# A change to a kernel

A Trainium2 kernel in raw Bass. Each change is traced through the code before it is run; then its result is given, and at the end why.

## The inputs

From the reference program:

~~~python
D_MODEL = 1024
BATCH = 1
SEQ = 1024
DEPTH = 1
DEC_BATCH = 8
DEC_SEQ = 16
PAST_LEN = 256
CHUNK = 64
MIX_WIDTH = D_MODEL
M_HEADS = 4
R_HEADS = 4
M_WIDTH = MIX_WIDTH // 2
R_WIDTH = MIX_WIDTH - M_WIDTH
M_DH = M_WIDTH // M_HEADS
R_DH = R_WIDTH // R_HEADS
IN_WIDTH = 4 * M_WIDTH + 2 * M_HEADS + 4 * R_WIDTH
I_OFF = 4 * M_WIDTH
F_OFF = I_OFF + M_HEADS
ROPE_BASE = 10000.0
PEER_HEADS = 8
PEER_NKEYS = 128
PEER_NEXP = PEER_NKEYS * PEER_NKEYS
PEER_DQ = 256
PEER_TOPK = 16
PEER_BLOCK = 128
LN_EPS = 1e-5
HEAD_EPS = 1e-6
ALPHA = (2.0 * DEPTH) ** 0.25
BETA = (8.0 * DEPTH) ** -0.25
kernel_name = "hymba_mlstm_retention_peer_stream_step"
F32 = jnp.float32
_drawn_inputs = setup_inputs
def setup_inputs(seed: int = 0) -> dict:
    key = jax.random.key(seed)
    ks = jax.random.split(key, 24)
    nrm = lambda k, shp, s: jax.random.normal(k, shp, F32) * s
    D = D_MODEL
    b_in = nrm(ks[10], (DEPTH, IN_WIDTH), 0.02)
    b_in = b_in.at[:, F_OFF:F_OFF + M_HEADS].add(jnp.linspace(3.0, 6.0, M_HEADS))
    w_in = nrm(ks[9], (DEPTH, D, IN_WIDTH), D ** -0.5)
    vcols = jnp.zeros((IN_WIDTH,), F32).at[2 * M_WIDTH:3 * M_WIDTH].set(1.0)
    vcols = vcols.at[F_OFF + M_HEADS + 2 * R_WIDTH:F_OFF + M_HEADS + 3 * R_WIDTH].set(1.0)
    w_in = w_in * (1.0 + (BETA - 1.0) * vcols)
    return {
        "x_prompt": nrm(ks[0], (BATCH, SEQ, D), 1.0),
        "x_sample": nrm(ks[1], (DEC_BATCH, DEC_SEQ, D), 1.0),
        "c_prompt": nrm(ks[2], (BATCH, D), 1.0),
        "c_sample": nrm(ks[3], (DEC_BATCH, D), 1.0),
        "state_mlstm_C": nrm(ks[4], (DEPTH, DEC_BATCH, M_HEADS, M_DH, M_DH), 0.1),
        "state_mlstm_n": nrm(ks[5], (DEPTH, DEC_BATCH, M_HEADS, M_DH), 0.5),
        "state_mlstm_m": nrm(ks[6], (DEPTH, DEC_BATCH, M_HEADS), 0.5),
        "state_ret_S": nrm(ks[7], (DEPTH, DEC_BATCH, R_HEADS, R_DH, R_DH), 0.1),
        "w_ada": nrm(ks[8], (DEPTH, D, 6 * D), D ** -0.5),
        "b_ada": nrm(ks[11], (DEPTH, 6 * D), 0.02),
        "w_in": w_in,
        "b_in": b_in,
        "head_g": 1.0 + nrm(ks[12], (DEPTH, MIX_WIDTH), 0.02),
        "w_out": nrm(ks[13], (DEPTH, MIX_WIDTH, D), BETA * MIX_WIDTH ** -0.5),
        "ln1_g": 1.0 + nrm(ks[14], (DEPTH, D), 0.02),
        "ln1_b": nrm(ks[15], (DEPTH, D), 0.02),
        "w_pq": nrm(ks[16], (DEPTH, D, PEER_HEADS * PEER_DQ), D ** -0.5),
        "sub_keys": nrm(ks[17], (DEPTH, 2, PEER_NKEYS, PEER_DQ // 2), (PEER_DQ // 2) ** -0.5),
        "expert_u": nrm(ks[18], (DEPTH, PEER_NEXP, D), D ** -0.5),
        "expert_v": nrm(ks[19], (DEPTH, PEER_NEXP, D), BETA * PEER_HEADS ** -0.5),
        "ln2_g": 1.0 + nrm(ks[20], (DEPTH, D), 0.02),
        "ln2_b": nrm(ks[21], (DEPTH, D), 0.02),
    }
def setup_inputs(seed=0):
    import zlib
    import numpy as np
    out = dict(_drawn_inputs(seed))
    spreads = {}
    factors = {'head_g': 63.976, 'ln2_g': 24.513, 'ln2_b': 23.392}
    for name, (base, spread) in spreads.items():
        noise = np.random.default_rng([zlib.crc32(name.encode()), seed]).standard_normal(out[name].shape)
        drawn = base * np.exp(spread * noise) if base else spread * noise
        out[name] = __import__('jax').numpy.asarray(drawn.astype(out[name].dtype))
    for name, factor in factors.items():
        out[name] = (out[name] * factor).astype(out[name].dtype)
    return out
~~~

## The kernel

This version passes the check below. Parts that the changes do not touch are left out, as marked.

~~~python
from contextlib import ExitStack, contextmanager
import concourse.bass as bass
from concourse import mybir
F32 = mybir.dt.float32
U32 = mybir.dt.uint32
BF16 = mybir.dt.bfloat16
F32R = mybir.dt.float32r
ALU = mybir.AluOpType
ACT = mybir.ActivationFunctionType
AX = mybir.AxisListType.X
P = 128
D = 1024
KC = D // P
SEQ, SEQS, SLEN = 1024, 8, 16
NP = SEQ // P
NB = NP + 1
SB = NB - 1
NTOK = NB * P
H = 4
DH = 128
# ... lines 21 to 26 left out
LN_EPS = 1e-5
HEAD_EPS = 1e-6
# ... lines 29 to 38 left out
TD = ND * P
# ... lines 40 to 49 left out
def constants(np):
# ... lines 51 to 60 left out
    last = np.zeros((128, 128))
# ... lines 62 to 84 left out
class Order:
    def __init__(self, eng):
        self.eng, self.sem = eng, OWN[eng.engine]
        self.restart()
    def link(self, ins):
        self.n += 1
        ins.then_inc(self.sem, 1)
        self.eng.wait_ge(self.sem, self.n)
    def restart(self):
        self.eng.sem_clear(self.sem)
        self.n = 0
def alone(eng):
    eng.sem_inc(TICK[eng.engine], 1)
TICK, OWN = {}, {}
@contextmanager
def semaphores(nc, tag=""):
    taken = []
    def sem(name):
        taken.append(nc.alloc_semaphore(name=tag + name))
        return taken[-1]
    yield sem
    nc.clear_and_free_semaphores(taken)
    nc.all_engine_barrier()
def build(nc, a, o):
    with ExitStack() as top:
        def own_sem(name):
            return top.enter_context(nc.semaphore(name))
        def dram(name, shape):
            return nc.dram_tensor(name, shape, F32).ap()
        for eng in (nc.scalar, nc.vector, nc.gpsimd):
            TICK[eng.engine] = own_sem(f"tick_{len(TICK)}")
        for eng in (nc.vector, nc.gpsimd):
            OWN[eng.engine] = own_sem(f"order_{len(OWN)}")
        mod_d = dram("mod_d", [9, 6 * D])
        x1_d = dram("x1_d", [NTOK, D])
        h2_d = dram("h2_d", [NTOK, D])
        gath_d = dram("gath_d", [NG * P, D])
        y_d = dram("y_d", [NTOK, 2 * H, DH])
        weight_d = dram("weight_d", [NK, NK, TD])
        cst = top.enter_context(nc.sbuf_tensor("cst", [P, NLATE], F32))
        ones = top.enter_context(nc.sbuf_tensor("ones", [P, P], F32))
        def const(name, lo=0, n=None):
            at, w = CAT[name]
            src, at = (cst, at) if at < NLATE else (cst_mix[0], at - NLATE)
            return src[:, at + lo:at + (w if n is None else lo + n)]
        cst_mix = []
# ... lines 131 to 153 stand in the diff
            experts, gates = keep("experts", [P, NG, SLOTS], U32), keep("gates", [P, NG, SLOTS])
            with ExitStack() as front:
                h2T_hi = front.enter_context(nc.sbuf_tensor("h2T_hi", [P, KC, TD], F32R))
                ub = front.enter_context(nc.sbuf_tensor("ub", [P, 2, KC, P], F32))
                uhi = front.enter_context(nc.sbuf_tensor("uhi", [P, 2, KC, P], F32R))
                ulo = front.enter_context(nc.sbuf_tensor("ulo", [P, 2, KC, P], F32R))
                vhi = front.enter_context(nc.sbuf_tensor("vhi", [P, GS, D], F32R))
                w = front.enter_context(nc.sbuf_tensor("w", [P, 2, TD], F32))
            with ExitStack() as front:
                x1_tail = front.enter_context(nc.sbuf_tensor("x1_tail", [P, ND, D], F32))
                front.enter_context(nc.sbuf_tensor("under_ub", [P, 2, KC, P], F32))
                rows_tail = front.enter_context(nc.sbuf_tensor("rows_tail", [P, 4, D], F32))
# ... lines 166 to 169 left out
            with nc.sbuf_tensor("h2T", [P, KC, TD + P], F32) as h2T:
# ... lines 171 to 174 left out
            first = First(sem, h2T_hi, ub, uhi)
            routed = routing_phase(nc, block, a, sem, h2_d, weight_d, const, h2T, experts, gates, arena, w_stored, first, out,
                                   wq, keysT)
            acc = arena[:, 8 * D:(8 + ND - 1) * D].rearrange("p (t d) -> p t d", d=D)
            vres = [late.enter_context(nc.psum_tensor(f"vr{i}", [P, D], F32)) for i in range(2)]
            expert_phase(nc, block, a, o, sem, mod_d, x1_d, h2_d, gath_d, weight_d, const, h2T, (h2T_hi, h2T_lo), experts,
# ... lines 181 to 183 left out
def load_mod_rows(eng, dst, mod_d, part, b, done):
    cols = slice(part * D, (part + 1) * D)
    if b < NP:
        eng.dma_start(dst, mod_d[0, cols].partition_broadcast(P)).then_inc(done, 16 * SEQS)
    else:
        for s in range(SEQS):
            eng.dma_start(dst[s * SLEN:(s + 1) * SLEN, :],
                          mod_d[1 + s, cols].partition_broadcast(SLEN)).then_inc(done, 16)
WCOL = 512
NQ, QROWS = 4, 32
QCOL = WCOL // NQ
NCB = 6 * D // WCOL
FIRST = 2 * D // WCOL
class Modulation:
    def __init__(self, nc, a, sem, mod_d, wa, cT, rows):
        self.a, self.mod_d, self.wa, self.cT = a, mod_d, wa, cT
        self.NBUF = wa.shape[1]
        self.b9, self.out = rows
        self.loaded = [sem(f"m_w{i}") for i in range(self.NBUF)]
# ... lines 203 to 215 stand in the diff
        r = c % self.NBUF
        if k0 == 0:
            pe.wait_ge(self.loaded[r], 16 * (NQ + 1) * (c // self.NBUF + 1))
            if c >= 2:
                pe.wait_ge(self.taken, c - 1)
        for k in range(k0, k1):
            for j in range(NQ):
                mm = pe.matmul(bank[QROWS * j:QROWS * (j + 1), :], self.cT[:, k, :],
                               self.wa[:, r, k, j * QCOL:(j + 1) * QCOL], start=(k == 0), stop=(k == KC - 1))
        if k1 == KC:
            mm.then_inc(self.prod_done, 1)
    def take(self, dve, c, bank):
        one = 1.0 if c * WCOL // D in (1, 4) else 0.0
        dve.wait_ge(self.prod_done, c + 1)
        if 2 <= c < FIRST + 2:
            dve.wait_ge(self.turned, c - 1)
        elif c >= FIRST + 2:
            dve.wait_ge(self.stored[c % 2], 16 * NQ * ((c - FIRST) // 2))
# ... lines 234 to 238 left out
    def store(self, pool, c):
        pool.wait_ge(self.taken, c + 1)
        for j in range(NQ):
            at = c * WCOL + j * QCOL
            pool.dma_start(self.mod_d[:, at:at + QCOL], self.out[QROWS * j:QROWS * j + 9, c % 2, :]
                           ).then_inc(self.stored[c % 2], 16)
    def all_stored(self, eng, n):
        for i in range(2):
            eng.wait_ge(self.stored[i], 16 * NQ * len(range(FIRST + i, n, 2)))
class Mix:
    def __init__(self, nc, ctx, sem, W, W_parts, hgc):
        def sb(name, shape):
            return ctx.enter_context(nc.sbuf_tensor(name, shape, F32))
        def parts(name, shape):
            return ctx.enter_context(nc.sbuf_tensor(name, shape, F32R))
        self.hT_hi, self.hT_lo = parts("hT_hi", [P, KC, NTOK]), parts("hT_lo", [P, KC, NTOK])
        self.G = {n: sb("g_" + n, [P, NB, H]) for n in
                  ("i", "f", "lf", "b", "a", "R", "mp", "M", "bE", "ME", "nM", "inter", "dec", "wend", "floor", "t")}
        self.decS = sb("decS", [P, SEQS, H])
        self.W = W
        self.Whi, self.Wlo, self.hgc = W_parts[0:1], W_parts[1:2], hgc
        self.w_in, self.b_in = sem("c_w"), [sem(f"c_b{i}") for i in range(2)]
        self.state_stored = [sem("c_st0"), sem("c_st1")]
        self.w_hi, self.w_lo, self.hg_in = sem("c_whi"), sem("c_wlo"), sem("c_hg")
# ... lines 263 to 267 left out
    def load_bias(self, sp, a, hd):
        if hd < 2 * H:
            sp.dma_start(self.bh[:, hd % 2, :, :], a["b_heads"][hd].partition_broadcast(P)).then_inc(self.b_in[hd % 2], 16)
    def split_hi(self, act, hd, k):
        if k == 0:
            act.wait_ge(self.w_in, 16 * (hd + 1))
            if hd == 2 * H:
                act.wait_ge(self.hg_in, 16)
        scale = 1.0 if hd < 2 * H else self.hgc[:, k:k + 1]
        act.activation(self.Whi[hd % 2][:, k, :], self.W[:, k, :], ACT.Copy, scale=scale).then_inc(self.w_hi, 1)
    def split_lo(self, dve, hd, k):
        dve.wait_ge(self.w_hi, KC * hd + k + 1)
        dst, hi = self.Wlo[hd % 2][:, k, :], self.Whi[hd % 2][:, k, :].bitcast(F32)
# ... lines 281 to 290 left out
def mixer_banks(nc, ctx, tag=""):
    def ps(name, shape):
        return ctx.enter_context(nc.psum_tensor(tag + name, shape, F32))
# ... lines 294 to 297 left out
def norm_gate_phase(nc, a, o, sem, cT, cst, cst_mix, ones, const, mix, md):
# ... lines 299 to 301 left out
    with ExitStack() as ctx:
        def sb(name, shape):
            return ctx.enter_context(nc.sbuf_tensor(name, shape, F32))
# ... lines 305 to 312 left out
        with ExitStack() as c2:
            def sb2(name, shape):
                return c2.enter_context(nc.sbuf_tensor(name, shape, F32))
# ... lines 316 to 319 left out
            st, mv, sd, rs = sb2("st", [P, 2, 2, 6]), sb2("mv", [P, 2, 2]), sb2("sd", [P, 2, 1]), sb2("rs", [P, 2, 1])
# ... lines 321 to 330 left out
            block = c2.enter_context(nc.Block())
# ... lines 332 to 360 left out
            def _(act):
                act.wait_ge(c_in, 16)
                act.activation(e[:, :, :], cT[:, :, 0:9], ACT.Exp, scale=-1.0).then_inc(exp_done, 1)
# ... lines 364 to 368 left out
                for b in range(NB):
                    act.wait_ge(var_ready, b + 1)
                    act.activation(sd[:, b % 2, :], mv[:, b % 2, 1:2], ACT.Sqrt).then_inc(sd_ready, 1)
# ... lines 372 to 374 left out
                act.wait_ge(md.turned, FIRST)
                act.activation(modT[:, :, :], modT_ps, ACT.Copy).then_inc(mT_ready, 1)
                for n, (lo, hi) in enumerate(GROUP + ((NP * P, NTOK),)):
                    for k in range(KC):
                        act.wait_ge(f_done, KC * n + k + 1)
                        act.activation(hT_hi[:, k, lo:hi], hTf[:, k, lo:hi], ACT.Copy).then_inc(hi_done, 1)
                for j in range(3):
                    act.wait_ge(gT_ps, 1 + j // 2)
                    rows, n = slice(QROWS * j, QROWS * j + 2 * H), P if j == 2 else 4 * P
                    act.activation(gT[rows, 0:n], in_ps[rows, 0:n], ACT.Copy).then_inc(gT_done, 1)
# ... lines 385 to 467 left out
        with ExitStack() as c2:
# ... lines 469 to 474 left out
            bm_ready, end_ps, args_ready, exps_ready, y_ready, y_ps, m_stored = (
# ... lines 476 to 480 left out
            block = c2.enter_context(nc.Block())
# ... lines 482 to 502 left out
            def _(pe):
# ... lines 504 to 516 left out
                for b in range(NB):
# ... lines 518 to 520 left out
                    pe.matmul(rows[b % 2], ones[:, :], diag[:, b % 2, :, :], start=True, stop=True).then_inc(row_ps, 1)
# ... lines 522 to 525 left out
                pe.matmul(ends[:, SB, :], const("last", P, P), bR[:, SB, :], start=True, stop=True).then_inc(end_ps, 1)
                pieces(PER * 4)
                pe.wait_ge(y_ready, 1)
# ... lines 529 to 531 left out
            def _(act):
# ... lines 533 to 535 left out
                act.activation(g["t"], g["t"], ACT.Ln, bias=1.0).then_inc(ln_ready, 1)
# ... lines 537 to 543 left out
            def _(dve):
# ... lines 545 to 547 left out
                for lo, name in ((0, "i"), (H, "f")):
                    part = [P, 2, 4, H]
                    bias = bg[:, lo:lo + H]
# ... lines 551 to 599 left out
                dve.tensor_scalar(g["floor"], g["floor"], -1.0, None, ALU.mult).then_inc(args_ready, 1)
                dve.wait_ge(exps_ready, 1)
                dve.tensor_scalar(g["wend"], g["wend"], KSCALE, None, ALU.mult)
                dve.tensor_tensor(Y[:, :, :], const("seqfirst").unsqueeze(2).broadcast_to([P, SEQS, H]),
                                  G["dec"][:, SB, :].unsqueeze(1).broadcast_to([P, SEQS, H]), ALU.mult
                                  ).then_inc(y_ready, 1)
# ... lines 606 to 612 stand in the diff
    SPLITS = {2: (0, 1), 3: (2, 3), 4: (4, 5), 5: (6, 7)}
    VW = DH + 1
    STEPS = [(hd, b) for hd in range(2 * H) for b in range(NB)]
    CHUNKS = ((0, 3), (3, 6), (6, 8))
    with ExitStack() as c2:
        def sb2(name, shape):
            return c2.enter_context(nc.sbuf_tensor(name, shape, F32))
        zps, qk_ps, m_ps, s_ps, in_ps, xo_ps, kv_ps = mixer_banks(nc, c2)
        bh = mix.bh = sb2("bh", [P, 2, 4, DH])
        for parts, name in ((mix.Whi, "Whi1"), (mix.Wlo, "Wlo1")):
            parts.append(c2.enter_context(nc.sbuf_tensor(name, [P, KC, 4 * DH], F32R)))
        yr, gt, hs, st = sb2("y_r", [P, 2, DH]), sb2("gt", [P, 2, DH]), sb2("hs", [P, DH]), sb2("h_st", [P, 6])
        tanh_done, gate_ready, y_st = sem("c_tanh"), sem("c_gate"), [sem(f"c_y{i}") for i in range(2)]
# ... lines 626 to 641 left out
        z_done, z_taken, z_ready = sem("c_z"), sem("c_zt"), sem("c_zr")
# ... lines 643 to 646 left out
        y_ready, tab_in = sem("c_yr"), sem("c_tab")
        tab = mix.tab = sb2("tab", [P, NCONST - NKEEP])
        kw_ready, stored = sem("c_kw"), mix.state_stored
        zeroed = sem("c_zero")
        def flat(bank):
            return bank[:, :, :].rearrange("p a b -> p (a b)")
        def states_by(hd):
            return sum(32 if x < H else 16 for x in range(hd % 2, hd + 1, 2))
        def stored_by(hd):
# ... lines 656 to 662 stand in the diff
                hh, grp, h = hd % 2, hd // H, hd % H
                if hd == 0:
                    mix.load_bias(sp, a, 0)
                    sp.dma_start(tab[:, :], a["consts"][:, NKEEP:NCONST]).then_inc(tab_in, 16)
                if hd == 1:
                    sp.dma_start(mix.hgc[:, :], a["hg_cols"]).then_inc(mix.hg_in, 16)
                mix.load_head(sp, a, hd + 1)
                mix.load_bias(sp, a, hd + 1)
                if hd >= 2:
                    sp.wait_ge(stored[hh], stored_by(hd - 2))
                src = a["state_ret_S"] if grp else a["state_mlstm_C"]
                sp.dma_start(Cs[:, hh, :, 0:DH], src[0, :, h, :, :].rearrange("b d e -> d b e")
                             ).then_inc(cs_in[hh], 16)
                if not grp:
                    sp.dma_start(Cs[:, hh, :, DH:VW],
                                 a["state_mlstm_n"][0, :, h, :].rearrange("b d -> d b").unsqueeze(2),
# ... lines 679 to 695 stand in the diff
                    pool.wait_ge(c_ready, n + 1)
                    pool.dma_start((S_p if grp else C_p)[0, 0, h, :, :], C[:, hh, 0:DH]).then_inc(stored[hh], 16)
                    if not grp:
                        pool.dma_start(n_p[0, 0, h, :].unsqueeze(1), C[:, hh, DH:VW],
                                       allow_slow_non_contiguous=True).then_inc(stored[hh], 16)
                elif b == SB:
                    pool.wait_ge(c_ready, n + 1)
                    pool.dma_start((S_s if grp else C_s)[0, :, h, :, :].rearrange("b d e -> d b e"),
                                   Cs[:, hh, :, 0:DH]).then_inc(stored[hh], 16)
                    if not grp:
                        pool.dma_start(n_s[0, :, h, :].rearrange("b d -> d b").unsqueeze(2),
                                       Cs[:, hh, :, DH:VW], allow_slow_non_contiguous=True).then_inc(stored[hh], 16)
            mix.states_stored = [(stored[hd % 2], stored_by(hd)) for hd in (2 * H - 2, 2 * H - 1)]
        @block.tensor
        def _(pe):
            def project(n, k0, k1):
# ... lines 712 to 714 left out
                if k0 == 0:
                    if b == 0:
                        pe.wait_ge(mix.w_lo, KC * (hd + 1))
                    if n >= 2:
                        pe.wait_ge(z_taken, n - 1)
                cols = slice(b * P, (b + 1) * P)
# ... lines 721 to 724 left out
                if k1 == KC:
                    mm.then_inc(z_done, 1)
            def queries(n):
# ... lines 728 to 731 left out
                else:
                    pe.wait_ge(z_taken, n + 1)
# ... lines 734 to 786 left out
        def _(act):
            act.wait_ge(zeroed, 3)
            for n, (hd, b) in enumerate(STEPS):
# ... lines 790 to 792 left out
                if b == SB:
                    for s in range(SEQS):
                        act.activation(qTs[:, s, s * SLEN:(s + 1) * SLEN], qk_ps[:, 0, s * SLEN:(s + 1) * SLEN],
                                       ACT.Copy)
                act.activation(qT[:, :, :], qk_ps[:, 0:2, :], ACT.Copy).then_inc(qk_copied, 1)
                if not grp:
                    act.wait_ge(mrow_done, n + 1)
                    act.activation(dm[:, :], m_ps[:, 0, :], ACT.Exp, bias=G["a"][:, b, h:h + 1]).then_inc(dm_ready, 1)
                if n >= 2:
                    act.wait_ge(y_ready, n - 1)
                if grp:
                    act.activation(gt[:, pb, :], zc[:, pb, 2 * DH:3 * DH], ACT.Silu).then_inc(gate_ready, 1)
                else:
# ... lines 806 to 811 stand in the diff
                scale = const("interR", H * (b == SB), H)[:, h:h + 1] if grp else G["inter"][:, b, h:h + 1]
                act.activation(xo[:, 0:vw], xo_ps[:, 0:vw], ACT.Copy, scale=scale).then_inc(inter_ready, 1)
                if b in SPLITS:
                    if b == 2 and hd:
                        act.wait_ge(z_done, NB * hd)
                    for k in SPLITS[b]:
                        mix.split_hi(act, hd + 1, k)
        @block.vector
        def _(dve):
            own = Order(dve)
            dve.wait_ge(zeroed, 3)
            def prepare(n):
# ... lines 824 to 827 left out
                if b == 0:
                    if hd >= 2:
                        dve.wait_ge(stored[hh], stored_by(hd - 2))
                    own.link(dve.memset(C[:, hh, :], 0.0))
                dve.wait_ge(z_done, n + 1)
                if b == 0:
                    dve.wait_ge(mix.b_in[hh], 16 * (hd // 2 + 1))
                    if hd == H:
                        dve.wait_ge(tab_in, 16)
                dve.tensor_tensor(zc[:, pb, 0:4 * DH].rearrange("p (c d) -> p c d", c=4), zps[pb][:, :, :],
                                  bh[:, hh, :, :], ALU.add).then_inc(z_taken, 1)
                dve.wait_ge(z_taken, n + 1)
# ... lines 840 to 876 left out
            def close(n):
# ... lines 878 to 895 left out
                else:
                    dve.wait_ge(cs_in[hh], states_by(hd))
                    for bank, (lo, hi) in zip((kv_ps[:, :], flat(m_ps), flat(s_ps)), CHUNKS):
                        for s in range(lo, hi):
                            dc = const("decR", H, H)[:, h:h + 1] if grp else decS[:, s, h:h + 1]
                            ins = dve.scalar_tensor_tensor(Cs[:, hh, s, 0:vw], Cs[:, hh, s, 0:vw], dc,
                                                           bank[:, (s - lo) * vw:(s - lo + 1) * vw], ALU.mult, ALU.add)
                    ins.then_inc(c_ready, 1)
                own.link(dve.bn_stats(st[:, :], hs[:, :]))
                own.link(dve.bn_aggr(hstat[:, b, hd, :], st[:, :]))
                dve.wait_ge(gate_ready, n + 1)
                if n >= 2:
                    dve.wait_ge(y_st[pb], 16 * (n // 2))
                dve.scalar_tensor_tensor(yr[:, pb, :], hs[:, :], hstat[:, b, hd, 0:1], gt[:, pb, :], ALU.subtract, ALU.mult
                                         ).then_inc(y_ready, 1)
            prepare(0)
            for n in range(len(STEPS)):
                middle(n)
# ... lines 914 to 951 stand in the diff
        def _(sp):
# ... lines 953 to 963 stand in the diff
                if b >= 2:
                    sp.wait_ge(x1_ready, b - 1)
                sp.dma_start(xb[:, b % 2, :], x_block(a, b)).then_inc(x_in[b % 2], 16)
                if b == 0:
                    for dst, src in ((l1g, "ln1_g"), (l1b, "ln1_b")):
                        sp.dma_start(dst[:, :], a[src][0].partition_broadcast(P)).then_inc(l1_in, 16)
                if b + 2 < NB:
                    load_block(b + 2)
                if b in LAST:
                    sp.wait_ge(md.stored[LAST[b] % 2], 16 * NQ * ((LAST[b] - FIRST) // 2))
                    md.load(sp, LAST[b])
                if b == 1:
                    sp.wait_ge(rows_in, 16 * 2 * SEQS)
                    for dst, part in ((g1, 2), (sh2, 3)):
                        load_mod_rows(sp, dst[:, 1, :], mod_d, part, SB, rows_in)
                    md.all_stored(sp, SCALE[-1] + 1)
                    load_mod_rows(sp, sc2[:, 0, :], mod_d, 4, 0, sc_in)
# ... lines 981 to 988 stand in the diff
                rows = slice(b * P, (b + 1) * P)
                pool.wait_ge(h2_ready, b + 1)
                pool.dma_start(x1_d[rows, :], x1[:, b % 2, :]).then_inc(stored[b % 2], 16)
                pool.dma_start(h2_d[rows, :], h2[:, b % 2, :]).then_inc(stored[b % 2], 16)
                if b - 2 in LAST:
                    md.store(pool, LAST[b - 2])
            pool.wait_ge(stored[0], 32 * (NB // 2 + 1))
            pool.wait_ge(stored[1], 32 * (NB // 2))
            md.all_stored(pool, NCB)
        @block.scalar
        def _(act):
# ... lines 1000 to 1010 stand in the diff
                    act.wait_ge(o_done, b - 1)
# ... lines 1012 to 1035 stand in the diff
            def turn(b):
                pe.wait_ge(y_ready, b + 1)
                if b:
                    pe.wait_ge(lo_done, b)
# ... lines 1040 to 1045 stand in the diff
                    turn(b + 1)
                pe.wait_ge(lo_done, b + 1)
                if b >= 2:
                    pe.wait_ge(x1_ready, b - 1)
                for c in range(2):
                    if b == 0 and c == 1:
                        for m in SCALE:
                            md.product(pe, m, mps[m % 2][:, 0:QCOL])
                        turn(1)
                        pe.wait_ge(mix.w_lo, KC * (2 * H + 2))
                    for k in range(KC):
                        for i, (x, w) in enumerate(((yT_hi, mix.Whi), (yT_hi, mix.Wlo), (yT_lo, mix.Whi))):
                            mm = pe.matmul(ops[b % 2][:, c * 512:(c + 1) * 512], x[:, b % 2, k, :], w[c][:, k, :],
                                           start=(k == 0 and i == 0), stop=(k == KC - 1 and i == 2))
                mm.then_inc(o_done, 1)
# ... lines 1061 to 1063 left out
        def _(dve):
# ... lines 1065 to 1073 left out
            def normalise(n, dst, src, scale, shift):
                dve.wait_ge(var_ready, n)
                own.link(dve.scalar_tensor_tensor(dst, src, mv2[:, 0:1], scale, ALU.subtract, ALU.mult))
                dve.wait_ge(sd_ready, n)
                own.link(dve.reciprocal(sd2[:, :], sd2[:, :]))
                return dve.scalar_tensor_tensor(dst, dst, sd2[:, :], shift, ALU.mult, ALU.add)
            def low(b):
                dve.wait_ge(hi_done, b + 1)
                for i in range(2):
# ... lines 1083 to 1092 stand in the diff
                md.take(dve, m, mps[m % 2][:, 0:QCOL])
            low(1)
            for done, n in mix.states_stored:
                dve.wait_ge(done, n)
            for b in range(NB):
                xv, hv, r = x1[:, b % 2, :], h2[:, b % 2, :], b // NP
                if b >= 2:
                    dve.wait_ge(stored[b % 2], 32 * (b // 2))
                dve.wait_ge(rows_in, 16 * (2 if b < NP else 4) * SEQS)
                dve.wait_ge(o_done, b + 1)
                own.link(dve.tensor_tensor(hv, ops[b % 2][:, :], g1[:, r, :], ALU.mult))
                dve.wait_ge(x_in[b % 2], 16 * (b // 2 + 1))
                ins = dve.scalar_tensor_tensor(hv, xb[:, b % 2, :], ALPHA, hv, ALU.mult, ALU.add)
                ins.then_inc(x1_ready, 1)
                dve.wait_ge(x1_ready, b + 1)
# ... lines 1108 to 1110 left out
                own.link(normalise(n1, xv, hv, l1g[:, :], l1b[:, :]))
                n2 = stats(xv)
                if b + 2 < NB:
                    low(b + 2)
                if b == 0:
                    dve.wait_ge(sc_in, 16 * 2 * SEQS)
                normalise(n2, hv, xv, sc2[:, r, :], sh2[:, r, :]).then_inc(h2_ready, 1)
# ... lines 1118 to 1127 stand in the diff
class Routed:
    def __init__(self, s_free, over):
        self.s_free, self.over = s_free, over
RING, HT, GS = 8, TD // 2, 4
class First:
    def __init__(self, sem, h2T_hi, ub, uhi):
        self.h2T_hi, self.ub, self.uhi = h2T_hi, ub, uhi
        self.u_in, self.h2_in = [sem(f"x_u{i}") for i in range(2)], sem("x_h2")
        self.hi_done, self.u_hi = sem("x_hi"), sem("x_uhi")
        self.landed, self.experts_ready = [sem(f"x_l{i}") for i in range(RING)], sem("x_er")
# ... lines 1138 to 1140 left out
def load_gathered_h2(eng, h2, h2_d, gb, done):
    eng.dma_start(h2, h2_d[TD + gb * P:TD + (gb + 1) * P, :].rearrange("t (k p) -> t k p", p=P)).then_inc(done, 16)
def routing_phase(nc, block, a, sem, h2_d, weight_d, const, h2T, experts, gates, arena, w_stored, first, out, wq, keysT):
    ident, iota = const("ident"), const("iota")
    QUADS = P // 4
    NPT, NH = 3, 4
    with ExitStack() as ctx:
        def sb(name, shape, dt=F32):
            return ctx.enter_context(nc.sbuf_tensor(name, shape, dt))
# ... lines 1150 to 1177 left out
        blk_in, h2T_ps, h2T_done, q_ps, q_done, s_ps, s_free = (
# ... lines 1179 to 1187 left out
        def quads(b, q):
            lo, n = dealt(b - 1), dealt(b) - dealt(b - 1)
            first = QP + 1 if b == 1 else 0
            at, all_ = max(q - first, 0), QUADS - first
            return range(lo + n * at // all_, lo + n * (at + (q >= first)) // all_)
# ... lines 1193 to 1197 left out
        QN = 5
        S0 = Q0 + -(-HC * KC // QN)
        PACE = 6
        QP = 4
        @block.sync
# ... lines 1203 to 1212 stand in the diff
                             ).then_inc(w_first[hc], 16)
            for j in range(1, 4):
                cols = slice(4 * j * P, 4 * (j + 1) * P)
                sp.dma_start(wq[:, :, cols], a["w_pq"][0, :, cols].rearrange("(k p) n -> p k n", p=P)
                             ).then_inc(w_in_[j], 16)
            if NB > 1:
                out.all_rows_stored(sp)
                sp.wait_ge(h2T_ps, 1)
                sp.dma_start(h2[:, :], h2_d[1 * P:(1 + 1) * P, :]).then_inc(blk_in, 16)
            def body(b, slot, dense):
                if b + 2 < NB:
                    at = (b + 2) * P
                    sp.wait_ge(h2T_ps, b + 2)
                    sp.dma_start(h2[:, :], h2_d[at:at + P, :]).then_inc(blk_in, 16)
                if b == NB - 1:
                    sp.wait_ge(q_ps, 4 * NB)
                    load_gathered_h2(sp, h2T[:, :, TD:TD + P], h2_d, 0, first.h2_in)
                    for n in range(2):
                        sp.dma_start(first.ub[:, n, :, :], a["expert_uT"][n]).then_inc(first.u_in[n], 16)
# ... lines 1232 to 1240 left out
        def _(pe):
            def front(b, slot, q):
                if q == 0:
                    pe.wait_ge(blk_in, 16 * b + 16)
# ... lines 1245 to 1269 left out
            def scores(g):
                if g == 0:
                    pe.wait_ge(out.x1_ready, NB)
# ... lines 1273 to 1323 left out
        def _(act):
            def front(b, slot, q):
# ... lines 1326 to 1330 left out
                for j in range(4):
# ... lines 1332 to 1334 left out
                    act.activation(qT[:, 4 * j:4 * j + 4, :], qps[j % 2][:, :, :], ACT.Copy).then_inc(q_done, 1)
            act.wait_ge(kT_ps, 1)
            act.activation(keysT[:, :, :], qps[0][:, 0:2, :], ACT.Copy).then_inc(kT_done, 1)
            act.wait_ge(out.x1_ready, NB)
# ... lines 1339 to 1347 left out
            def body(b, slot, dense):
                for q in range(QUADS):
                    if q == 1 and slot is not None:
                        front(b + 1, slot, q)
                    if q == QP and 1 <= b <= ND:
                        assert b <= NPT or dealt(b - 1) >= QUADS * (b - NPT)
                        act.wait_ge(pickT_ps, b)
                        act.activation(pickT[:, (b - 1) % NPT, :, :], qps[1][:, 0:3, :], ACT.Copy).then_inc(pickT_done, 1)
                    for n in quads(b, q):
# ... lines 1357 to 1364 left out
                        act.activation(stage[:, half, :, at:at + 4].rearrange("j i t -> j t i"),
                                       wps[n % 2][:, :, :], ACT.Copy).then_inc(w_done, 1)
# ... lines 1367 to 1372 left out
            act.activation(first.h2T_hi[:, :, 0:HT], h2T[:, :, 0:HT], ACT.Copy).then_inc(first.hi_done, 1)
            act.wait_ge(first.u_in[0], 16)
            act.activation(first.uhi[:, 0, :, :], first.ub[:, 0, :, :], ACT.Copy).then_inc(first.u_hi, 1)
            act.activation(first.h2T_hi[:, :, HT:TD], h2T[:, :, HT:TD], ACT.Copy).then_inc(first.hi_done, 1)
# ... lines 1377 to 1530 left out
def expert_phase(nc, block, a, o, sem, mod_d, x1_d, h2_d, gath_d, weight_d, const, h2T, h2T_parts, experts, gates, acc, vres,
                 arena, w_stored, x1_tail, rows_tail, first, routed, ulo, vhi, w):
    GROUPS = NK // GS
# ... lines 1534 to 1541 left out
    for n in range(NK):
        last = gone_by[-1] if n else 0
# ... lines 1544 to 1548 left out
    with ExitStack() as ctx:
        def sb(name, shape, dt=F32):
            return ctx.enter_context(nc.sbuf_tensor(name, shape, dt))
# ... lines 1552 to 1561 left out
        vps = [ctx.enter_context(nc.psum_tensor(f"v5{i}", [P, 512], F32)) for i in range(2)]
# ... lines 1563 to 1570 left out
        LAST = GROUPS - 1
# ... lines 1572 to 1576 left out
        eps, st = sb("f_eps", [P, 1]), sb("f_st", [P, 2, 2, 6])
# ... lines 1578 to 1586 left out
        res_done, eps_ready, t_ready, var_ready, sd_ready = sem("f_res"), sem("f_eps"), sem("f_t"), sem("f_var"), sem("f_sd")
        h_ready, s_ready, y_ready, y_stored = sem("f_h"), sem("f_s"), sem("f_y"), sem("f_st")
# ... lines 1589 to 1684 left out
        def _(pe):
            def act_product(n):
                pe.wait_ge(u_hi, n + 1)
                for c in range(2):
# ... lines 1689 to 1692 left out
                    cols = slice(c * HT, (c + 1) * HT)
# ... lines 1694 to 1702 left out
            def v_product(g, half):
                for kind, u in HALF[half]:
                    if kind == "rot":
                        t, h = ROT[u]
                        at = NR * g + u
                        out, first = vps[at % 2][:, :], True
                        if at >= 2:
                            pe.wait_ge(v_taken, at - 1)
                    else:
                        t, h = RES[u]
                        out, first = vres[t][:, h * 512:(h + 1) * 512], g == 0
# ... lines 1714 to 1792 left out
        def _(dve):
# ... lines 1794 to 1833 left out
            def multiply(n, c):
                cols = slice(c * HT, (c + 1) * HT)
# ... lines 1836 to 1852 left out
            for c in range(2):
                cols = slice(c * HT, (c + 1) * HT)
# ... lines 1855 to 1859 left out
            for n in range(NK):
                g, s = divmod(n, GS)
                taken = g and s < 2
                first, more = at[0], gone_by[n] - at[0]
# ... lines 1864 to 1958 left out
~~~

## The check

Each version is built for the chip and then run in the instruction-level simulator with its race detector on. The run must end, and the outputs must be finite and agree with the reference within bounds. A version can fail by a data race, a semaphore race, a deadlock, NaN or inf, wrong values, a read of memory that it has not written, or a refusal by the build. The simulator fills memory that was never written with NaN and refuses most reads of bytes that still belong to an earlier tile.

## Change 1, to the kernel above

~~~diff
--- before.py
+++ after.py
@@ -131,23 +131,30 @@
         sem = top.enter_context(semaphores(nc))
         whole = top.enter_context(ExitStack())
         with ExitStack() as mid:
+            eps = mid.enter_context(nc.sbuf_tensor("eps", [P, 2], F32))
+            hrs = mid.enter_context(nc.sbuf_tensor("hrs", [P, NB, 2 * H], F32))
             cst_mix.append(mid.enter_context(nc.sbuf_tensor("cst_mix", [P, NKEEP - NLATE], F32)))
             cT = mid.enter_context(nc.sbuf_tensor("cT", [P, KC, QROWS], F32))
             hstat = mid.enter_context(nc.sbuf_tensor("hstat", [P, NB, 2 * H, 2], F32))
             hgc = mid.enter_context(nc.sbuf_tensor("hgc", [P, KC], F32))
             W = mid.enter_context(nc.sbuf_tensor("W", [P, KC, 4 * DH], F32))
             W_parts = [mid.enter_context(nc.sbuf_tensor(name, [P, KC, 4 * DH], F32R)) for name in ("Whi0", "Wlo0")]
+            with ExitStack() as front:
+                wa_o = front.enter_context(nc.sbuf_tensor("wa_o", [P, 2, KC, WCOL], F32))
+                yb = front.enter_context(nc.sbuf_tensor("yb", [P, NY, 2 * H, DH], F32))
             with ExitStack() as ctx:
                 mix = Mix(nc, ctx, sem, W, W_parts, hgc)
-                early = ctx.enter_context(semaphores(nc))
                 with ExitStack() as first:
+                    early = first.enter_context(semaphores(nc))
                     wa = first.enter_context(nc.sbuf_tensor("wa", [P, 2, KC, WCOL], F32))
                     rows = [first.enter_context(nc.sbuf_tensor(name, [P, 2, QCOL], F32)) for name in ("b9", "mod")]
                     md = Modulation(nc, a, sem, mod_d, wa, cT, rows)
                     norm_gate_phase(nc, a, o, early, cT, cst, cst_mix[0], ones, const, mix, md)
-                heads_phase(nc, a, o, early, ones, const, mix, y_d, hstat)
-            block = whole.enter_context(nc.Block())
-            out = output_phase(nc, block, a, sem, mod_d, x1_d, h2_d, y_d, hstat, const, md, mix)
+                md.wa = wa_o
+                ahead = Ahead(sem, md, yb, eps, hrs, hstat, y_d)
+                block = whole.enter_context(nc.Block())
+                heads_phase(nc, block, a, o, sem, ones, const, mix, y_d, hstat, ahead)
+            out = output_phase(nc, block, a, sem, mod_d, x1_d, h2_d, const, md, mix, ahead)
         with ExitStack() as late:
             def keep(name, shape, dt=F32):
                 return late.enter_context(nc.sbuf_tensor(name, shape, dt))
@@ -203,13 +210,18 @@
         self.prod_done, self.taken = sem("m_prod"), sem("m_taken")
         self.stored, self.turned = [sem(f"m_st{i}") for i in range(2)], sem("m_turn")
     def load(self, sp, c):
-        r, cols = c % self.NBUF, slice(c * WCOL, (c + 1) * WCOL)
         if c >= self.NBUF:
             sp.wait_ge(self.taken, c - self.NBUF + 1)
+        self.load_bias(sp, c)
+        self.load_weights(sp, c)
+    def load_bias(self, sp, c):
+        r = c % self.NBUF
         for j in range(NQ):
             at = c * WCOL + j * QCOL
             sp.dma_start(self.b9[QROWS * j:QROWS * (j + 1), r, :],
                          self.a["b_ada"][0, at:at + QCOL].partition_broadcast(QROWS)).then_inc(self.loaded[r], 16)
+    def load_weights(self, sp, c):
+        r, cols = c % self.NBUF, slice(c * WCOL, (c + 1) * WCOL)
         sp.dma_start(self.wa[:, r, :, :], self.a["w_ada"][0, :, cols].rearrange("(k p) n -> p k n", p=P)
                      ).then_inc(self.loaded[r], 16)
     def product(self, pe, c, bank, k0=0, k1=KC):
@@ -606,7 +618,46 @@
                 md.take(dve, MOD[3], mod_bank(MOD[3]))
                 dve.wait_ge(y_ps, 1)
                 own.link(dve.tensor_copy(decS[:, :, :].rearrange("p b h -> p (b h)"), yps))
-def heads_phase(nc, a, o, sem, ones, const, mix, y_d, hstat):
+NY = 3
+SCALE, LAST = (NCB - 4, NCB - 3), {2: NCB - 2, 4: NCB - 1}
+class Ahead:
+    EARLY = NB - 2
+    def __init__(self, sem, md, yb, eps, rs, hstat, y_d):
+        self.md, self.yb, self.eps, self.rs, self.hstat, self.y_d = md, yb, eps, rs, hstat, y_d
+        self.blk_in, self.y_scaled = [sem(f"d_yb{i}") for i in range(NY)], sem("d_y")
+        self.eps_ready, self.root_ready, self.rs_ready = sem("d_eps"), sem("d_root"), sem("d_rs")
+    def heads(self, steps, z_done, z_taken, y_ready, y_st):
+        self.steps, self.z_done, self.z_taken, self.y_ready, self.y_st = steps, z_done, z_taken, y_ready, y_st
+    def load_block(self, sp, b):
+        last = self.steps - NB + b
+        for i in range(2):
+            sp.wait_ge(self.y_st[i], 16 * len(range(i, last + 1, 2)))
+        sp.dma_start(self.yb[:, b % NY, :, :], self.y_d[b * P:(b + 1) * P, :, :]).then_inc(self.blk_in[b % NY], 16)
+    def all_y_stored(self, eng):
+        for i in range(2):
+            eng.wait_ge(self.y_st[i], 16 * len(range(i, self.steps, 2)))
+    def begin(self, sp):
+        sp.wait_ge(self.z_done, self.steps)
+        self.load_block(sp, 0)
+        self.load_block(sp, 1)
+        for c in SCALE:
+            self.md.load_weights(sp, c)
+    def roots(self, act, lo, hi):
+        act.wait_ge(self.eps_ready, 2)
+        act.wait_ge(self.y_ready, self.steps - NB + hi)
+        act.activation(self.rs[:, lo:hi, :], self.hstat[:, lo:hi, :, 1], ACT.Sqrt, bias=self.eps[:, 0:1]
+                       ).then_inc(self.root_ready, 1)
+    def inverses(self, dve, own, lo, hi, n):
+        dve.wait_ge(self.root_ready, n)
+        own.link(dve.reciprocal(self.rs[:, lo:hi, :], self.rs[:, lo:hi, :]))
+        dve.tensor_scalar(self.rs[:, lo:hi, 0:H], self.rs[:, lo:hi, 0:H], 0.5, None, ALU.mult).then_inc(self.rs_ready, 1)
+    def scale_y(self, act, b):
+        act.wait_ge(self.rs_ready, 1 if b < self.EARLY else 2)
+        act.wait_ge(self.blk_in[b % NY], 16 * (b // NY + 1))
+        for h in range(2 * H):
+            ins = act.activation(self.yb[:, b % NY, h, :], self.yb[:, b % NY, h, :], ACT.Copy, scale=self.rs[:, b, h:h + 1])
+        ins.then_inc(self.y_scaled, 1)
+def heads_phase(nc, block, a, o, sem, ones, const, mix, y_d, hstat, ahead):
     _, _, C_p, n_p, _, S_p, C_s, n_s, _, S_s = o
     ident = const("ident")
     G, decS, table = mix.G, mix.decS, mix.table
@@ -656,7 +707,7 @@
             return 2 * states_by(hd)
         def rotated(n):
             return n - H * NB + 1
-        block = c2.enter_context(nc.Block())
+        ahead.heads(len(STEPS), z_done, z_taken, y_ready, y_st)
         @block.sync
         def _(sp):
             for hd in range(2 * H):
@@ -679,17 +730,19 @@
                                  allow_slow_non_contiguous=True).then_inc(cs_in[hh], 16)
                 for b in range(NB):
                     n = NB * hd + b
+                    if n == len(STEPS) - 2:
+                        ahead.begin(sp)
                     sp.wait_ge(y_ready, n + 1)
                     sp.dma_start(y_d[b * P:(b + 1) * P, hd, :], yr[:, n % 2, :]).then_inc(y_st[n % 2], 16)
                     if n == len(STEPS) - 3:
                         mix.load_head(sp, a, 2 * H + 1)
-            for i in range(2):
-                sp.wait_ge(y_st[i], 16 * len(range(i, len(STEPS), 2)))
         @block.gpsimd
         def _(pool):
             pool.memset(qTs[:, :, :], 0.0).then_inc(zeroed, 1)
             pool.memset(zc[:, 0, 4 * DH:4 * DH + 1], 1.0).then_inc(zeroed, 1)
             pool.memset(zc[:, 1, 4 * DH:4 * DH + 1], 1.0).then_inc(zeroed, 1)
+            pool.memset(ahead.eps[:, 0:1], HEAD_EPS).then_inc(ahead.eps_ready, 1)
+            pool.memset(ahead.eps[:, 1:2], LN_EPS).then_inc(ahead.eps_ready, 1)
             for n, (hd, b) in enumerate(STEPS):
                 hh, grp, h = hd % 2, hd // H, hd % H
                 if b == NP - 1:
@@ -806,6 +859,9 @@
                     act.activation(gt[:, pb, :], zc[:, pb, 2 * DH:3 * DH], ACT.Tanh, scale=0.5).then_inc(tanh_done, 1)
                     act.wait_ge(tanh_done, n + 1)
                     act.activation(gt[:, pb, :], gt[:, pb, :], ACT.Identity, bias=1.0).then_inc(gate_ready, 1)
+                if n == len(STEPS) - 1:
+                    ahead.roots(act, 0, ahead.EARLY)
+                    ahead.scale_y(act, 0)
                 act.wait_ge(num_done, n + 1)
                 if n:
                     act.wait_ge(c_ready, n)
@@ -914,38 +970,33 @@
                 if n + 1 < len(STEPS):
                     prepare(n + 1)
                 close(n)
-def output_phase(nc, block, a, sem, mod_d, x1_d, h2_d, y_d, hstat, const, md, mix):
+                if n == len(STEPS) - 2:
+                    ahead.inverses(dve, own, 0, ahead.EARLY, 1)
+def output_phase(nc, block, a, sem, mod_d, x1_d, h2_d, const, md, mix, ahead):
     ident = const("ident")
-    NH = 2 * H
     with ExitStack() as ctx:
         def sb(name, shape):
             return ctx.enter_context(nc.sbuf_tensor(name, shape, F32))
-        md.wa = sb("wa_o", [P, 2, KC, WCOL])
-        NY = 3
+        sb("front_o", [P, 2 * KC * WCOL + NY * 2 * H * DH])
+        yb, eps = ahead.yb, ahead.eps
+        yT_hi, yT_lo = (ctx.enter_context(nc.sbuf_tensor(name, [P, 2, KC, P], F32R)) for name in ("yT_hi", "yT_lo"))
+        l1g, l1b = sb("l1g", [P, D]), sb("l1b", [P, D])
+        g1, sc2, sh2 = sb("g1", [P, 2, D]), sb("sc2", [P, 2, D]), sb("sh2", [P, 2, D])
         for parts, name in ((mix.Whi, "Whi_o"), (mix.Wlo, "Wlo_o")):
             parts[1] = ctx.enter_context(nc.sbuf_tensor(name, [P, KC, D // 2], F32R))
-        l1g, l1b = sb("l1g", [P, D]), sb("l1b", [P, D])
-        g1, sc2, sh2 = sb("g1", [P, 2, D]), sb("sc2", [P, 2, D]), sb("sh2", [P, 2, D])
-        yb = sb("yb", [P, NY, NH, DH])
-        blk_in = [sem(f"d_yb{i}") for i in range(NY)]
         xb = sb("xo_x", [P, 2, D])
-        eps = sb("eps", [P, 2])
-        rs = sb("hrs", [P, NB, NH])
-        yT_hi, yT_lo = (ctx.enter_context(nc.sbuf_tensor(name, [P, 2, KC, P], F32R)) for name in ("yT_hi", "yT_lo"))
         x1 = sb("x1", [P, 2, D])
         h2 = sb("h2", [P, 2, D])
         st2, mv2, sd2 = sb("st32", [P, 2, 6]), sb("mv32", [P, 2]), sb("sd32", [P, 1])
         tps = [ctx.enter_context(nc.psum_tensor(f"t3{i}", [P, 4, P], F32)) for i in range(2)]
         ops = [ctx.enter_context(nc.psum_tensor(f"o3{i}", [P, D], F32)) for i in range(2)]
         mps = [ctx.enter_context(nc.psum_tensor(f"mod_o{i}", [P, WCOL], F32)) for i in range(2)]
-        SCALE, LAST = (NCB - 4, NCB - 3), {2: NCB - 2, 4: NCB - 1}
         sc_in = sem("d_sc")
         md.b9 = sb("b9_o", [P, 2, QCOL])
         md.out = md.b9
         l1_in, rows_in, x_in = sem("d_l1"), sem("d_rows"), [sem("d_x0"), sem("d_x1")]
         y_ready, yT_ps, hi_done, lo_done, o_done, stored = (
-            sem("d_y"), sem("d_yTp"), sem("d_yh"), sem("d_yl"), sem("d_o"), [sem("d_st0"), sem("d_st1")])
-        eps_ready, root_ready, rs_ready = sem("d_eps"), sem("d_root"), sem("d_rs")
+            ahead.y_scaled, sem("d_yTp"), sem("d_yh"), sem("d_yl"), sem("d_o"), [sem("d_st0"), sem("d_st1")])
         var_ready, sd_ready = sem("d_var"), sem("d_sd")
         x1_ready, h2_ready = sem("d_x1r"), sem("d_h2")
         @block.sync
@@ -953,11 +1004,9 @@
             def load_block(b):
                 if b >= NY:
                     sp.wait_ge(yT_ps, b - NY + 1)
-                sp.dma_start(yb[:, b % NY, :, :], y_d[b * P:(b + 1) * P, :, :]).then_inc(blk_in[b % NY], 16)
-            load_block(0)
-            load_block(1)
+                ahead.load_block(sp, b)
             for c in SCALE:
-                md.load(sp, c)
+                md.load_bias(sp, c)
             for dst, part in ((g1, 2), (sh2, 3)):
                 load_mod_rows(sp, dst[:, 0, :], mod_d, part, 0, rows_in)
             for b in range(NB):
@@ -981,8 +1030,6 @@
                     load_mod_rows(sp, sc2[:, 1, :], mod_d, 4, SB, sc_in)
         @block.gpsimd
         def _(pool):
-            pool.memset(eps[:, 0:1], HEAD_EPS).then_inc(eps_ready, 1)
-            pool.memset(eps[:, 1:2], LN_EPS).then_inc(eps_ready, 1)
             for c in SCALE:
                 md.store(pool, c)
             for b in range(NB):
@@ -1000,11 +1047,6 @@
             def root(n):
                 act.wait_ge(var_ready, n)
                 act.activation(sd2[:, :], mv2[:, 1:2], ACT.Sqrt, bias=eps[:, 1:2]).then_inc(sd_ready, 1)
-            def scale_y(b):
-                act.wait_ge(blk_in[b % NY], 16 * (b // NY + 1))
-                for h in range(NH):
-                    ins = act.activation(yb[:, b % NY, h, :], yb[:, b % NY, h, :], ACT.Copy, scale=rs[:, b, h:h + 1])
-                ins.then_inc(y_ready, 1)
             def high(b):
                 act.wait_ge(yT_ps, b + 1)
                 if b >= 2:
@@ -1012,24 +1054,19 @@
                 for i in range(2):
                     cp = act.activation(yT_hi[:, b % 2, 4 * i:4 * i + 4, :], tps[i][:, :, :], ACT.Copy)
                 cp.then_inc(hi_done, 1)
-            act.wait_ge(eps_ready, 2)
-            act.activation(rs[:, :, :], hstat[:, :, :, 1], ACT.Sqrt, bias=eps[:, 0:1]).then_inc(root_ready, 1)
-            act.wait_ge(rs_ready, 1)
-            scale_y(0)
-            for k in range(2):
+            high(0)
+            ahead.roots(act, ahead.EARLY, NB)
+            ahead.scale_y(act, 1)
+            for k in range(KC):
                 mix.split_hi(act, 2 * H + 1, k)
-            high(0)
-            for k in range(2, KC):
-                mix.split_hi(act, 2 * H + 1, k)
-            scale_y(1)
-            scale_y(2)
+            ahead.scale_y(act, 2)
             high(1)
             for b in range(NB):
                 root(2 * b + 1)
                 if b + 2 < NB:
                     high(b + 2)
                 if b + 3 < NB:
-                    scale_y(b + 3)
+                    ahead.scale_y(act, b + 3)
                 root(2 * b + 2)
         @block.tensor
         def _(pe):
@@ -1040,6 +1077,7 @@
                 for k in range(KC):
                     mm = pe.transpose(tps[k // 4][:, k % 4, :], yb[:, b % NY, k, :], ident)
                 mm.then_inc(yT_ps, 1)
+            pe.wait_ge(ahead.z_taken, ahead.steps)
             turn(0)
             for b in range(NB):
                 if 1 <= b < NB - 1:
@@ -1083,10 +1121,9 @@
                     part = (slice(None), b % 2, slice(4 * i, 4 * i + 4), slice(None))
                     ins = dve.tensor_tensor(yT_lo[part], tps[i][:, :, :], yT_hi[part].bitcast(F32), ALU.subtract)
                 ins.then_inc(lo_done, 1)
-            dve.wait_ge(root_ready, 1)
-            own.link(dve.reciprocal(rs[:, :, :], rs[:, :, :]))
-            dve.tensor_scalar(rs[:, :, 0:H], rs[:, :, 0:H], 0.5, None, ALU.mult).then_inc(rs_ready, 1)
             low(0)
+            ahead.inverses(dve, own, ahead.EARLY, NB, 2)
+            ahead.all_y_stored(dve)
             for k in range(KC):
                 mix.split_lo(dve, 2 * H + 1, k)
             for m in SCALE:
@@ -1118,10 +1155,10 @@
                 dve.wait_ge(h2_ready, b + 1)
                 if b - 2 in LAST:
                     md.take(dve, LAST[b - 2], mps[LAST[b - 2] % 2][:, 0:QCOL])
-        return Out(md.prod_done, yT_ps, o_done, x1_ready, stored)
+        return Out(md.prod_done, o_done, x1_ready, stored)
 class Out:
-    def __init__(self, prod_done, yT_ps, o_done, x1_ready, stored):
-        self.prod_done, self.yT_ps, self.o_done, self.x1_ready, self.stored = prod_done, yT_ps, o_done, x1_ready, stored
+    def __init__(self, prod_done, o_done, x1_ready, stored):
+        self.prod_done, self.o_done, self.x1_ready, self.stored = prod_done, o_done, x1_ready, stored
     def all_rows_stored(self, eng):
         eng.wait_ge(self.stored[0], 32 * (NB // 2 + 1))
         eng.wait_ge(self.stored[1], 32 * (NB // 2))
@@ -1203,10 +1240,9 @@
         def _(sp):
             sp.wait_ge(out.prod_done, NCB)
             sp.dma_start(keys, a["sub_keys"][0].rearrange("c n d -> n c d")).then_inc(keys_in, 16)
-            sp.wait_ge(out.yT_ps, NB)
+            sp.wait_ge(out.o_done, NB)
             sp.wait_ge(out.stored[0], 32)
             sp.dma_start(h2[:, :], h2_d[0 * P:(0 + 1) * P, :]).then_inc(blk_in, 16)
-            sp.wait_ge(out.o_done, NB)
             for hc in range(4):
                 cols = slice(hc * P, (hc + 1) * P)
                 sp.dma_start(wq[:, :, cols], a["w_pq"][0, :, cols].rearrange("(k p) n -> p k n", p=P)
~~~

### Trace

1. Hunks in order.
 - Top level: `eps`, `hrs` move to `mid`. `wa_o`, `yb` are allocated in a `front` stack that closes before `Mix`. `early` is scoped to `first`. The Block opens before `heads_phase`, which now uses `sem`.
 - `Modulation.load` is split into `load_bias` and `load_weights`.
 - New `Ahead`: `d_yb*`, `d_y`, `d_eps`, `d_root`, `d_rs`; loads, roots, inverses, scaling.
 - `heads_phase`: inner Block gone. SP calls `begin` at n = 70 and loses its final `y_st` waits. Pool sets `eps`. ACT does `roots(0,7)` and `scale_y(0)` in step 71. DVE does `inverses` after `close(70)`.
 - `output_phase`: new SBUF order under `front_o`; ACT, PE and DVE preambles reordered; `z_taken` wait before `turn(0)`; `all_y_stored` before `split_lo`.
 - `Out` loses `yT_ps`; routing's h2 load waits `o_done` NB.

2. Constants: NP=8, NB=9, NTOK=1152, KC=8, 72 steps, NCB=12, FIRST=4, SCALE=(8,9), EARLY=7. Per partition, `wa_o` is 2·8·512·4=32768 bytes and `yb` 3·8·128·4=12288, together 45056. `front_o` holds 8192+3072=11264 floats, also 45056. `Mix` starts with `hT_hi` and `hT_lo`, 8·1152·4=36864 each, ending at 73728. So the two early buffers alias only hT.

3. Does `begin` overwrite hT while it is read? `sp.wait_ge(self.z_done, self.steps)` needs all 72 projections, each counted on its final matmul. The heads' projections are hT's consumers in this phase. Loads to `wa_o` and yb slots 0 and 1 follow that wait. Closed.

4. Does `begin` stall the heads? SP reaches n=70 after y_ready 70. `project(71)` needs z_taken 70, so `prepare(69)`, and nothing SP still has to do. `close(71)` needs `y_st[1]` at 16·35, whose last store is n=69, already issued. No cycle through SP.

5. Is y_d complete for block 0? `last`=63, so both semaphores must reach 16·32. They carry later stores too (68 and 69 may be in flight), and partial increments could in principle fill a count. But `close(n)` waits `y_st[pb]` at `16 * (n // 2)` before rewriting `yr`. Store 68 was therefore issued only after even stores through 66 completed, which is 16·34; store 69 only after odd stores through 67. Block 1 needs 33 and 32. Block 7 needs 36 and 35, block 8 needs 36 and 36, full counts for all relevant stores. Closed.

6. Can the ACT and DVE insertions deadlock? DVE order is middle(70), prepare(71), close(70), then `dve.wait_ge(self.root_ready, n)` with n=1. ACT must reach `roots` in step 71. Before it, ACT waits y_ready 70 (`n - 1`), has the qk copies of step 71, and does the Silu. `roots` itself needs y_ready 72−9+7=70, given by close(69). The qk product needs q and k from `prepare(71)`, issued before `inverses`. The tail of `prepare` and the ACT wait at the loop head are left out; nothing printed before `roots` needs `middle(71)`.
 - Then `scale_y(0)` needs rs_ready 1, which DVE supplies without step 71, and `blk_in[0]` 16, which SP issued in `begin`. `num_done` is waited on only afterwards. Closed on the printed lines.

7. Are roots right for blocks 0 to 6? hstat rows 0:7 end with n=69, covered by y_ready 70. The second call takes rows 7:9 at y_ready 72. `own.link` separates reciprocal from the halving. Blocks 7 and 8 wait rs_ready 2. `eps` has two Pool memsets and `eps_ready` 2 before its first read; the later `root` uses column 1 after the same wait on ACT. Closed.

8. With the barrier gone, which heads buffers can still be live? After its loop SP has passed y_ready 72, the last DVE heads operation. That operation depends on `gate_ready` and on the state products, so only the `yr` and C/Cs store DMAs can remain. Output offsets: yT 45056–61440, l1g/l1b to 69632, g1 to 77824, sc2 to 86016, sh2 to 94208, Whi_o to 110592, Wlo_o to 126976, xb to 135168, x1 to 143360, h2 to 151552.
 - yT lies within `hT_lo`, and ACT's `high(0)` waits `yT_ps`.
 - g1's second half starts at exactly 73728, on G. Its load comes after y_ready 72 and `load_block(3)`'s yT_ps 1, and G serves only mLSTM steps.
 - G (2304), decS (128), bh (4096) and Whi1/Wlo1 (32768) put `yr` no lower than about 113024. Whi_o ends at 110592, so ACT's `split_hi` misses it.
 - Wlo_o may cover `yr`; `ahead.all_y_stored(dve)` precedes `split_lo`. The step is safe for yr unless yr lies about 13 KB higher, which would put yr under xb.

9. Could xb or b9 overwrite Cs during its store? SP loads these without waiting for `states_stored`. Before the change, yT ended near 135460, was written before that wait by `high` and `low`, and passed, though behind the exit of the heads' inner Block; C and Cs likely lie beyond that. The new xb ends at 135168, below it. x1 and h2 are written by DVE after `mix.states_stored`. `b9_o` moves down by only about 320 bytes, and was already loaded without that wait. The Cs address is left out; nothing printed shows an overlap.

10. PSUM: `tps` takes the first two banks, `ops` the next four, `mps` the last two. `mixer_banks` names `zps` first; its body is left out. `pe.wait_ge(ahead.z_taken, ahead.steps)` covers DVE's reads of zps. The later banks are written only after `pe.wait_ge(lo_done, b + 1)`, and DVE's low(0) follows every heads read. No bank conflict is visible.

11. Output order: turn(0) needs y_scaled 1 (ACT step 71); high(0) needs turn(0); low(0) needs hi_done 1; inverses(2) needs root_ready 2, which ACT issues after high(0) with y_ready 72 already due. `split_lo` needs `split_hi`, which is on ACT after `scale_y(1)`. PE waits `w_lo` only in b=0, c=1. No circle.

12. Modulation: for c=8 and 9, weights (1 DMA) plus bias (4) still make 5·16. `product` waits the full `16 * (NQ + 1) * (c // NBUF + 1)`. The dropped `taken` waits (7 and 8) were met by takes 0 to 7 in the earlier phase. LAST chunks still use `load` with its wait.

13. Semaphores: `early` is cleared behind a barrier before the heads. The second `Order(dve)` clears its semaphore when every earlier link has been waited by the same engine. Heads' semaphores now live until the end; the total cannot be formed, but the printed phases suggest room.

14. Routing: its `h2` load used to wait `yT_ps`, fitting the old yb at 98304–110592. That range is now Whi_o, read by PE until o_done 9, and the wait changed to `sp.wait_ge(out.o_done, NB)`, which also implies every transpose. `keys` still waits `prod_done`, and wa_o keeps its place but for about 300 bytes. The area dead at o_done used to reach 65536; it now reaches about 61700, where l1g begins. Where `wq` ends is left out, so this window of under 4 KB remains a risk.

15. Weighing: no printed line yields a failure. The riskiest new access is the early load into `wa_o` and `yb` over hT, closed by `sp.wait_ge(self.z_done, self.steps)`. Residual doubt is a data race from unsettled addresses: `wq` against l1g, then Cs or yr. The forecast is a pass.

Verdict before the run: it passes the check (chance of passing: 75 in 100).

### Result

The version passed the check. It also gave the right result on a Trainium2 chip.

## Why change 1 passed

A near version read memory that it had not written, or went out of bounds:

~~~text
RuntimeError: Attempt to read data for sbuf tensor y_r (id: 59) accessed memory that's potentially conflicting with
  - Wlo_o (line 983, 
~~~

From that version to this one:

~~~diff
--- before.py
+++ after.py
@@ -634,4 +634,7 @@
             sp.wait_ge(self.y_st[i], 16 * len(range(i, last + 1, 2)))
         sp.dma_start(self.yb[:, b % NY, :, :], self.y_d[b * P:(b + 1) * P, :, :]).then_inc(self.blk_in[b % NY], 16)
+    def all_y_stored(self, eng):
+        for i in range(2):
+            eng.wait_ge(self.y_st[i], 16 * len(range(i, self.steps, 2)))
     def begin(self, sp):
         sp.wait_ge(self.z_done, self.steps)
@@ -1121,4 +1124,5 @@
             low(0)
             ahead.inverses(dve, own, ahead.EARLY, NB, 2)
+            ahead.all_y_stored(dve)
             for k in range(KC):
                 mix.split_lo(dve, 2 * H + 1, k)
~~~

The change removes the heads' inner Block and the final SP waits on `y_st`. The last `yr` stores can therefore still be reading SBUF when the output phase writes its own buffers. The overlap that the message names is `yr` under `Wlo_o`.

From the start of `front_o`, `Wlo_o` spans bytes 110592 to 126976. The printed Mix and heads tensors put `yr` no lower than 113024.

DVE writes `Wlo_o` in `split_lo`. The waits before it (`hi_done`, `root_ready`, `w_hi`) do not say that the last store has finished reading `yr`. `y_ready` at 72 says only that DVE wrote `yr`. `ahead.all_y_stored(dve)` supplies the missing order: it waits for 16·36 on each `y_st`, all 72 stores.

The near version differs only by lacking that method and its call. Its message names a read of `y_r` conflicting with `Wlo_o`. The message names the tensors, not the instructions; but the added wait counts only the store DMAs from `yr`, and it cures the fault, so the reader is one of the last of those stores, after `split_lo` had begun to write `Wlo_o`.

The rule comes from the code and the message: a buffer laid over a DMA's source needs that DMA known complete before a compute engine writes it, here by its full completion count. The Trainium skill's DMA page likewise says that only the full increment shows completion. The early writes into `wa_o` and `yb` are held by `sp.wait_ge(self.z_done, self.steps)`.

The trace in hindsight. The forecast was right. Step 8 decided it: "Wlo_o may cover `yr`; `ahead.all_y_stored(dve)` precedes `split_lo`". The near version confirms that overlap.

The recount agrees: 113024 as the lower bound for `yr`, 33 and 32 stores for block 1, 36 and 35 for block 7, 5·16 per modulation chunk.

Steps resting on left-out lines include 6 (the ACT loop head), 9 (where C and Cs lie), 10 (the body of `mixer_banks`), 13 (the semaphore total), 14 (the end of `wq`). The pass found no race or conflict there. Step 15 named the `hT` overlay as the riskiest access; the near version shows that the `yr` overlay, which it left among its doubts, also needed its own wait.

To carry over. When a change removes a barrier and the final DMA waits between two phases whose buffers overlap, list each store still reading an old buffer, and find a wait for its full count before the first write to the new buffer at that address, on the engine that makes that write or on one whose later signal it waits for.
